# A change to a kernel

A Trainium2 kernel in raw Bass. Each change is traced through the code before it is run; then its result is given, and at the end why.

## The inputs

From the reference program:

~~~python
D_MODEL = 1024
BATCH = 1
SEQ = 512
DEPTH = 2
HEAD_DIM = 64
RET_HEADS = 8
DIL_HEADS = 8
SB_HEADS = D_MODEL // HEAD_DIM
RET_WIDTH = RET_HEADS * HEAD_DIM
DIL_WIDTH = DIL_HEADS * HEAD_DIM
SB_WIDTH = SB_HEADS * HEAD_DIM
HYB_IN = 4 * RET_WIDTH + 3 * DIL_WIDTH
D_FF = 2816
BLOCK = 128
RET_CHUNK = 128
RET_ROPE_THETA = 10000.0
ROPE_THETA = 500000.0
ROPE_DIM = HEAD_DIM // 4
DILATED_PATTERNS = ((128, 1), (512, 4), (2048, 16))
NORM_EPS = 1e-6
GN_EPS = 1e-5
N_EVEN = (DEPTH + 1) // 2
N_ODD = DEPTH // 2
MIX_WIDTH = D_MODEL
POOL_WIDTH = D_MODEL // 2
POOL_WINDOWS = (2, 4, 8, 16)
POOL_GROUPS = len(POOL_WINDOWS)
POOL_GC = POOL_WIDTH // POOL_GROUPS
NSA_HEADS = (MIX_WIDTH - POOL_WIDTH) // HEAD_DIM
KV_GROUPS = 2
HEADS_PER_GROUP = NSA_HEADS // KV_GROUPS
N_BRANCH = 3
CMP_LEN = 32
CMP_STRIDE = 16
SEL_LEN = 64
SEL_TOPN = 16
WINDOW = 512
Q_BLOCK = 128
D_FF_2 = 4 * D_MODEL
ROPE_THETA_2 = 10000.0
EPS = 1e-6
NEG = -1e30
FORCED_SCORE = 1e4
def setup_inputs(seed=0):
    out = dict(first_inputs(seed))
    for name, value in second_inputs(seed + 1).items():
        if name != "x":
            out[name + "_2"] = value
    return out
def setup_inputs(seed=0):
    import zlib
    import numpy as np
    out = dict(_drawn_inputs(seed))
    spreads = {}
    factors = {'ffn1_norm': 3.903,
     'ffn2_norm': 5.185,
     'ret_gn': 6.666,
     'final_norm': 2.67,
     'b_mod_2': 2.736,
     'norm1_2': 6.794,
     'q_norm_2': 8.0,
     'k_norm_2': 8.0}
    for name, (base, spread) in spreads.items():
        noise = np.random.default_rng([zlib.crc32(name.encode()), seed]).standard_normal(out[name].shape)
        drawn = base * np.exp(spread * noise) if base else spread * noise
        out[name] = __import__('jax').numpy.asarray(drawn.astype(out[name].dtype))
    for name, factor in factors.items():
        out[name] = (out[name] * factor).astype(out[name].dtype)
    return out
~~~

## The kernel

This version passes the check below. Parts that the changes do not touch are left out, as marked.

~~~python
from contextlib import ExitStack
import numpy as np
import concourse.bass as bass
from concourse import mybir
P = 128
SEQ = 512
D = 1024
KC = D // P
TB = SEQ // P
HD = 64
DEPTH = 2
D_FF = 2816
D_FF_2 = 4096
RET_W = 512
SLAB = 2048
# ... lines 16 to 30 left out
    at = 0
# ... lines 32 to 48 left out
        self.slab = 0
# ... lines 50 to 52 left out
        self.norm = 0
        self.hnorms = 0
        self.order = range(KC)
        self.fresh = False
        self.pending_split = None
# ... lines 58 to 60 left out
        self.deferred = False
# ... lines 62 to 88 left out
def hybrid_stack_kernel(nc, A, out, stop=None):
    def slab_cols(w, c0, c1):
        return ("cols", w, c0, c1)
    phases = []
# ... lines 93 to 160 left out
        phases = phases[:stop]
# ... lines 162 to 167 left out
    with ExitStack() as ctx:
# ... lines 169 to 178 left out
        xT = sb("xT", [P, KC, SEQ])
        raw = sb("raw", [P, 2, SLAB])
        w_hi = sb("w_hi", [P, 2, SLAB], F32R)
        w_lo = sb("w_lo", [P, 2, SLAB], F32R)
        h_at = place[0]
        h_hi = sb("h_hi", [P, KC, SEQ], F32R)
        h_lo_at = place[0]
        h_lo = sb("h_lo", [P, KC, SEQ], F32R)
# ... lines 187 to 192 left out
        nbuf = sb("nbuf", [P, 2, SEQ])
        rstd = sb("rstd", [P, SEQ])
# ... lines 195 to 198 left out
        mods = sb("mods", [P, DEPTH * 48])
# ... lines 200 to 203 left out
        rcol = sb("rcol", [P, TB])
# ... lines 205 to 209 left out
        hn_r = act[:, 4:6].rearrange("p a t -> p (a t)").rearrange("p (w d) -> p w d", d=HD)
        gn_r = scr[:, 0:2].rearrange("p a t -> p (a t)").rearrange("p (w d) -> p w d", d=HD)
        hn_rk = act[:, 6].rearrange("p (w d) -> p w d", d=HD)
        cm_s = sb("cm_s", [P, 2, 32])
        pool_w = rstd[:, :].rearrange("p (g d) -> p g d", g=4)
        w2 = sb("w2", [P, 2, HD])
        hid = sb("hid", [P, 2, 32])
        k_cmp = sb("k_cmp", [P, 2, 32])
        v_cmp = sb("v_cmp", [P, 2, 4 * HD])
        p_cmp = nbuf[:, :, :].rearrange("p a t -> p (a t)").rearrange("p (i h n) -> p i h n", i=TB, h=8)
        assert place[0] <= 229368, place[0]
        ps = ctx.enter_context(nc.psum_tensor("ps", [P, 8, SEQ], F32))
        mod_rows = nc.dram_tensor("mod_rows", (DEPTH * 6, D), F32, kind="Internal").ap()
        def C(name, lo=0, n=None):
            at, width = CONST_COLS[name]
            return consts[:, at + lo:at + (width if n is None else lo + n)]
        def PR(name, i, n=1):
            at, _ = PARAM_COLS[name]
            return params[:, at + i:at + i + n]
        s = {}
# ... lines 230 to 236 stand in the diff
            "att_y", "sb_z", "sb_abs", "sb_e", "sb_ln", "sb_sp", "sb_msk", "sb_sum",
            "sb_cut", "sb_a", "sb_exp", "sb_o", "sb_y", "pl_sum", "pl_tail", "pl_x", "pl_mm", "gate_t",
            "gate_sig", "cm_w", "cm_kp", "cm_h", "cm_act", "cm_o", "cm_k", "kd_copy", "cb_s", "cb_sm",
            "cb_sub", "cb_exp", "cb_t", "cb_pt", "cb_mix", "cb_o", "cb_w", "cb_y", "nh_mm", "nh_t", "nh_v", "oq_hi", "oq_lo", "oq_mm", "oq_x", "mod_silu", "mod_mul", "mod_add", "mod_red",
            "mod_row", "mod_col", "mod_bias", "gmod_one", "gmod_done", "stored", "dve_chain", "act_chain",
# ... lines 242 to 252 left out
        def split_hi(eng, i, e):
            eng.wait_ge(w_loaded[e % 2], i * 16 + (32 - 16 * (e % 2)))
            if not isinstance(i, int) or i >= 2:
                eng.wait_ge(s["slab_used"], i - 1)
            eng.copy(w_hi[:, e % 2], raw[:, e % 2]).then_inc(s["w_hi_done"], 1)
        def split_lo(eng, i, e):
            eng.wait_ge(s["w_hi_done"], i + 1)
            eng.tensor_tensor(w_lo[:, e % 2], raw[:, e % 2], w_hi[:, e % 2].bitcast(F32),
                              ALU.subtract).then_inc(s["w_lo_done"], 1)
        def part_hi(eng, i, part, parts):
            if part == 0:
                eng.wait_ge(w_loaded[i % 2], i * 16 + (32 - 16 * (i % 2)))
                eng.wait_ge(s["slab_used"], i - 1)
            cols = slice(part * SLAB // parts, (part + 1) * SLAB // parts)
            ins = eng.copy(w_hi[:, i % 2, cols], raw[:, i % 2, cols])
            if part == parts - 1:
                ins.then_inc(s["w_hi_done"], 1)
        def part_lo(eng, i, part, parts):
            if part == 0:
                eng.wait_ge(s["w_hi_done"], i + 1)
            cols = slice(part * SLAB // parts, (part + 1) * SLAB // parts)
            ins = eng.tensor_tensor(w_lo[:, i % 2, cols], raw[:, i % 2, cols], w_hi[:, i % 2, cols].bitcast(F32), ALU.subtract)
            if part == parts - 1:
                ins.then_inc(s["w_lo_done"], 1)
        def step_range(c, n, last):
            return n if not last else max(n - 2, 0)
        def run_steps(eng, c, n, last, step):
            full = n if not last else max(n - 2, 0)
            first_then_pairs(eng, 0, full, lambda j, e: step(j, e, True))
            for j in range(full, n):
                step(j, j, False)
        def update_order(c):
# ... lines 285 to 301 stand in the diff
            for _ in range(n):
                pe.matmul(ps[:, bank], h_hi[:, 7, 0:P], h_hi[:, 7], start=True, stop=True)
        def keep_warm_by_weights(pe, c, n):
# ... lines 305 to 320 stand in the diff
                               start=True, stop=True)
            mm.then_inc(s["bcast_done"], 1)
# ... lines 323 to 332 stand in the diff
            c.slab += 1
            c.proj += 1
        def pe_proj(pe, c, n, kind):
            if n == 0:
                return
# ... lines 338 to 343 left out
            def step(j, e):
# ... lines 345 to 348 left out
                bank = 4 + 2 * ((q0 + e) % 2)
                if kind == "G":
                    wbuf, hbuf = (w_hi, w_lo), (h_hi, h_lo)
                    for k in range(KC):
                        for m, (a, b) in enumerate(THREE):
                            mm = pe.matmul(ps[0:24, bank], wbuf[a][:, (s0 + e) % 2, k * 256:k * 256 + 24], hbuf[b][:, k],
                                           start=(k == 0 and m == 0), stop=(k == KC - 1 and m == 2))
                    mm.then_inc(s["slab_used"], 1)
                    return
                if kind == "T":
                    proj_piece_T(pe, s0 + e, bank, 0, False)
# ... lines 360 to 362 left out
                wbuf, hbuf = (w_hi, w_lo), (h_hi, h_lo)
# ... lines 364 to 373 left out
                mm.then_inc(s["slab_used"], 1)
# ... lines 375 to 382 left out
        def dense_T(pe, c, n):
            for _ in range(n):
# ... lines 385 to 387 left out
                bank = 4 + 2 * (c.proj % 2)
                wbuf, hbuf = (w_hi, w_lo), (h_hi, h_lo)
                for piece in range(2):
                    for k in range(KC):
                        at = k * 256 + piece * P
                        for m, (a, b) in enumerate(THREE):
                            mm = pe.matmul(ps[:, bank + piece], wbuf[a][:, c.slab % 2, at:at + P], hbuf[b][:, k],
                                           start=(k == 0 and m == 0), stop=(k == KC - 1 and m == 2))
                            if piece == 1 and k == KC - 1 and m == 2:
                                mm.then_inc(s["slab_used"], 1)
# ... lines 398 to 400 left out
        def pe_next_half(pe, c):
            wbuf, hbuf = (w_hi, w_lo), (h_hi, h_lo)
            for j, kind in enumerate("TTVVTT"):
                pe.wait_ge(s["w_lo_done"], c.slab + 1)
                e = c.slab % 2
                for part in range(2):
                    p = 2 * j + part
                    bank = 6 + p % 2
# ... lines 409 to 415 left out
                    for t in (0,) if kind == "T" else (2 * part, 2 * part + 1):
                        for k in range(KC):
                            for m, (a, b) in enumerate(THREE):
                                first, final = k == 0 and m == 0, k == KC - 1 and m == 2
# ... lines 420 to 427 left out
                                if ticks == 48:
                                    mm.then_inc(s["slab_used" if part else "nh_mm"], 1)
# ... lines 430 to 435 left out
        def pe_out_half(pe, c, banks=(2, 3)):
            nb = len(banks)
            wbuf, hbuf = (w_hi, w_lo), (h_hi, h_lo)
            for d in range(KC):
# ... lines 440 to 445 left out
                for k in range(4):
                    at = k * SEQ + (d % 4) * P
                    for m, (a, b) in enumerate(THREE):
                        mm = pe.matmul(ps[:, banks[d % nb]], wbuf[a][:, c.slab % 2, at:at + P], hbuf[b][:, 4 + k],
                                       start=(k == 0 and m == 0), stop=(k == 3 and m == 2))
                        if k == 3 and m == 2:
                            mm.then_inc(s["slab_used" if d % 4 == 3 else "oq_mm"], 1)
# ... lines 453 to 458 left out
        def pe_outp(pe, c, n, after="act"):
            s0, r0 = c.slab, c.outp
            wbuf, abuf = (w_hi, w_lo), (a_hi, a_lo)
# ... lines 462 to 502 left out
            mm.then_inc(s["slab_used"], 1)
            def step(j, e):
# ... lines 505 to 508 left out
                mm.then_inc(s["slab_used"], 1)
            first_then_pairs(pe, 1, n - 1, step)
            begin(n - 1)
            for d in update_order(c):
                products(n - 1, 0, d, False, False)
                mm = products(n - 1, 1, d, False, True)
                mm.then_inc(s["slab_used" if d == update_order(c)[-1] else "bank_done"], 1)
# ... lines 516 to 519 left out
        def beside_proj(eng, c, n, last, step_work, split, a_split=None):
# ... lines 521 to 537 left out
        def a_split_hi(eng, c, j, e, ahead=0):
            if not isinstance(j, int) or j >= 2:
                eng.wait_ge(s["slab_used"], j + (c.slab - 1))
# ... lines 541 to 543 left out
            eng.copy(a_hi[:, (c.outp + e) % 2].rearrange("p (a t) -> p a t", a=2), src).then_inc(s["a_hi_done"], 1)
        def a_split_lo(eng, c, j, e, ahead=0):
# ... lines 546 to 551 left out
        def beside_outp(eng, c, n, last, split, a_split, begun):
# ... lines 553 to 563 left out
            def step(j, e, more, ahead):
                eng.wait_ge(s["slab_used"], j + (s0 + 1))
# ... lines 566 to 569 left out
            full = n - 2
# ... lines 571 to 576 left out
        def pe_rope(pe, c, xs, rot):
            for i, (x, o) in enumerate(xs):
# ... lines 579 to 581 left out
                pe.matmul(o, C(rot), x, start=True, stop=True).then_inc(s["rope_rot"], 1)
            c.rope += len(xs)
        def dve_rope(eng, c, xs, cos, sin, tmp):
            for i, (x, o) in enumerate(xs):
# ... lines 586 to 590 left out
                eng.tensor_tensor(xc, x, C(cos, 0, width), ALU.mult).then_inc(s["rope_cos"], 1)
                eng.wait_ge(s["rope_rot"], n + 1)
                eng.tensor_tensor(xs_, o, C(sin, 0, width), ALU.mult).then_inc(s["rope_sin"], 1)
                eng.wait_ge(s["rope_cos"], n + 1)
# ... lines 595 to 611 left out
        def dve_hn_factor(eng, c, m, w, col, upto=None, eps=EPS):
# ... lines 613 to 634 left out
        def qk_rows(h):
            return slice((h % 2) * HD, (h % 2) * HD + HD)
# ... lines 637 to 652 left out
        def pe_attention(pe, c, spec, pool=None):
# ... lines 654 to 656 left out
            for i in range(-1, n + 1):
# ... lines 658 to 683 left out
                if i >= 1:
# ... lines 685 to 689 left out
                    for o in range(2):
                        mm = pe.matmul(ps[qk_rows(o), o_bank(ag), I * P:], spec["v"](br, 2 * hp + o, I),
                                       pT[o][:, 4 * I * P:(3 * I + 4) * P], start=(I == 3), stop=(I == 0),
                                       skip_group_check=True)
# ... lines 694 to 706 left out
        def act_attention(eng, c, spec, hook):
            n = 4 * len(spec["pairs"])
            parts = spec["parts"]
            eng.preload_act_table_set("exp_and_others")
            for i in range(-1, n + 1):
# ... lines 712 to 732 left out
                if i >= 0 and i % 4 == 3:
                    ag = c.attg + i // 4
                    eng.wait_ge(s["att_r"], ag + 1)
                    eng.copy(nbuf[:, ag % 2], ps[:, r_bank(ag)]).then_inc(s["att_rc"], 1)
# ... lines 737 to 746 left out
        def dve_attention(eng, c, spec, hook, gain):
            n = 4 * len(spec["pairs"])
            n_mm = c.oq // 4 * 3
            for i in range(n + 2):
# ... lines 751 to 791 left out
                for d in range(KC):
                    if half_unit(spec, d) != i - 1:
                        continue
                    if d % 4 == 3:
                        eng.wait_ge(s["slab_used"], c.slab + d // 4 + 1)
# ... lines 797 to 809 left out
        def link(eng, ins, also=None):
# ... lines 811 to 817 left out
        def _(sp):
# ... lines 819 to 822 left out
            def load(n, fill):
                s0 = c.slab
                lo = min(max(0, 2 - s0), n)
                for j in range(lo):
                    load_slab(sp, s0 + j, s0 + j, lambda dst: fill(dst, j))
                    if s0 + j == 0:
                        sp.dma_start(xT[:, :, :], A["xT"]).then_inc(s["in_loaded"], 16)
                    elif s0 + j == 1:
                        sp.dma_start(consts[:, :], A["consts"]).then_inc(s["consts_loaded"], 16)
# ... lines 832 to 834 left out
            for pi, ph in enumerate(phases):
# ... lines 836 to 881 left out
                elif ph[0] == "rope" and not decays_asked:
                    decays_asked = True
                    sp.wait_ge(s["x_ready"], KC * sum(q[0] == "outp" for q in phases[:pi]))
                    sp.dma_start(scr[:, 0:8], A["decays"].rearrange("h p t -> p h t")).then_inc(s["dec_loaded"], 16)
                elif ph[0] == "nsa_pre" and ph[2] == 0:
                    l = ph[1]
                    before = phases[:pi]
                    sp.wait_ge(s["x_ready"], KC * sum(q[0] == "outp" or q[2:] == ("final",) for q in before))
                    for g in range(2):
                        rows_g = slice(g * HD, g * HD + HD)
                        sp.dma_start(scr[rows_g, 4:12].rearrange("p a t -> p (a t)").rearrange("p (b l o) -> p b l o", b=2, l=CMP_LEN),
                                     A["cmp_w1_2"][l].rearrange("b (l d) o -> d b l o", d=HD)).then_inc(s["cm_w"], 16)
                        sp.dma_start(w2[rows_g], A["cmp_w2_2"][l].rearrange("b d o -> d b o")).then_inc(s["cm_w"], 16)
                    sp.wait_ge(s["h_lo_done"], KC * sum(q[0] == "norm" and q[2] != "final" for q in before))
                    sp.dma_start(pool_w, A["pool_w_2"][l].rearrange("g c d -> c g d")).then_inc(s["cm_w"], 16)
            sp.wait_ge(s["x_ready"], KC * sum(ph[0] == "outp" or ph[2:] == ("final",) for ph in phases))
            sp.dma_start(out, xT[:, :, :]).then_inc(s["stored"], 16)
# ... lines 899 to 923 left out
        def slab_rope(c, j):
            bank = 4 + 2 * ((c.proj - 1) % 2)
            return [(act[:, 8 + j + 4 * a], ps[:, bank + a]) for a in range(2)]
        def last_turn(c):
            bank = 4 + 2 * ((c.proj - 1) % 2)
# ... lines 929 to 982 left out
        def beside_projection(eng, c, ph, last, split, mine, name, next_ph=None, only=None):
            for i in range(len(ph[2])) if only is None else [only]:
                eng.wait_ge(s["slab_used"], c.slab + 1)
                bank = 4 + 2 * (c.proj % 2)
# ... lines 987 to 990 left out
                if ph[0] == "projG":
                    if mine == 0:
                        eng.copy(gates_T, ps[0:24, bank]).then_inc(s[name], 1)
# ... lines 994 to 996 left out
                elif not c.deferred:
                    dst, src = evac_projection(ph, i, bank, mine)
                    (eng.copy if mine == 0 else eng.tensor_copy)(dst, src).then_inc(s[name], 1)
                elif ph[0] in ("projT", "retention") and mine == 1:
                    eng.wait_ge(s["rstd_done"], c.norm)
                    for piece in range(2):
                        dst, src = evac_projection(ph, i, bank, piece)
                        scale = ph[4] if ph[0] == "projT" and ph[4] is not None and i < 2 else 1.0
                        ins = eng.scalar_tensor_tensor(dst, src, scale, rstd[:, :], ALU.mult, ALU.mult)
                    ins.then_inc(s[name], 1)
                elif ph[0] == "projV" and mine == 0:
                    eng.wait_ge(s["rstd_done"], c.norm)
                    for b in range(TB):
                        dst, src = evac_projection(ph, i, bank, b // 2)
# ... lines 1011 to 1022 left out
        def _(pe):
            c = Cursor()
            pe.wait_ge(s["in_loaded"], 32)
            for ph in phases:
                if ph[0] == "norm":
                    c.norm += 1
                    c.hnorms += ph[2] != "final"
# ... lines 1030 to 1040 stand in the diff
                elif ph[0] == "proj":
                    pe_proj(pe, c, len(ph[2]), "T")
                elif ph[0] == "projT":
                    pe_proj(pe, c, len(ph[2]) - c.begun, "T")
                    c.begun = 0
# ... lines 1046 to 1088 left out
                elif ph[0] == "group_norm":
                    step = ph[1]
                    if step == 0:
                        pe.wait_ge(s["ret_copy"], 4)
                        for g in (0, 1):
                            pe.matmul(ps[:, g], C("bones"), act[:, g], start=True, stop=True).then_inc(s["ret_mean"], 1)
                    elif step == 1:
                        pe_hn_sum(pe, c, [nbuf[:, 0], nbuf[:, 1]], 0)
                        pe.wait_ge(s["ret_cen"], 2)
                        for g in (2, 3):
                            pe.matmul(ps[:, g - 2], C("bones"), act[:, g], start=True, stop=True).then_inc(s["ret_mean"], 1)
# ... lines 1100 to 1113 left out
                elif ph[0] == "stick":
# ... lines 1115 to 1125 left out
                    def sb_z(v):
# ... lines 1127 to 1138 left out
                        for o in range(2):
                            pe.matmul(sb_bank(u, o)[:, 0:SEQ - J * P], act[qk_rows(o), k_at + pair, J * P:(J + 1) * P],
                                      act[qk_rows(o), q_at + pair, J * P:], start=True, stop=True).then_inc(s["sb_z"], 1)
                    def sb_a(v):
# ... lines 1143 to 1148 left out
                        for o in range(2):
                            mm = pe.matmul(sb_bank(u, o)[:, 0:W], C("neg_tri"), sb_sp(u, o), start=False, stop=(J == 3),
                                           skip_group_check=True)
# ... lines 1152 to 1232 left out
                elif ph[0] == "nsa_pre":
# ... lines 1234 to 1274 left out
                    elif step == 4:
# ... lines 1276 to 1280 left out
                        pe_hn_sum(pe, c, [nbuf[:, 0], nbuf[:, 1]], 0)
# ... lines 1282 to 1292 left out
        def _(eng):
# ... lines 1294 to 1297 left out
            eng.activation(c_act[:, :], PR("c", 0, KC), ACT.Silu).then_inc(s["mod_silu"], 1)
            c.pending_split = lambda: split_hi(eng, 1, 1)
            for pi, ph in enumerate(phases):
                last = pi == last_slabs
                if ph[0] == "norm":
                    n = c.norm
                    c.deferred = ph[2] is None
                    for i, k in enumerate(c.order):
                        if c.outs:
# ... lines 1307 to 1322 stand in the diff
                        for i, k in enumerate(c.order):
                            eng.wait_ge(s["h_full"], KC * (c.hnorms - 6) + i + 1)
                            at = ph[2][0] * 48 + ph[2][1] * KC + k
                            eng.activation(h_hi[:, k], nbuf[:, i % 2], ACT.Identity, bias=mods[:, at:at + 1]
                                           ).then_inc(s["h_hi_done"], 1)
                    c.norm += 1
                    c.hnorms += ph[2] != "final"
                    if ph[2] == "final":
                        c.outs += 1
                        c.order = range(KC)
                elif ph[0] == "proj":
                    def work(j, e, bank, split):
                        q = c.proj + e
                        eng.wait_ge(s["slab_used"], j + (c.slab + 1))
# ... lines 1337 to 1342 left out
                        else:
                            eng.wait_ge(s["evac_dve"], j + (c.proj - 1))
                            eng.activation(stage[:, q % 2].rearrange("p (a t) -> p a t", a=2), ps[:, bank:bank + 2],
                                           ACT.Relu).then_inc(s["evac_act"], 1)
                    n = len(ph[2])
                    c.relus = c.proj - c.swiglus
                    beside_proj(eng, c, n, last, work, split_hi, a_split_hi)
# ... lines 1350 to 1355 stand in the diff
                    c.outs += 1
                    if c.pending_split and phases[pi + 1:] and phases[pi + 1][0] == "proj":
                        c.pending_split()
                        c.pending_split = None
                elif ph[0] in ("projT", "projV", "projG"):
# ... lines 1361 to 1365 left out
                elif ph[0] == "group_norm":
# ... lines 1367 to 1371 left out
                    if step in (0, 1):
                        if step == 1:
                            eng.wait_ge(s["hn_sum"], 1)
                        for i in range(2):
                            g = 2 * step + i
                            eng.wait_ge(s["ret_cen"], g + 1)
                            eng.activation(nbuf[:, i], act[:, g], ACT.Square).then_inc(s["hn_sq"], 1)
                elif ph[0] == "dilated":
                    wait_projections(eng, c)
                    c.base = 16
                    def hook(i):
                        if 2 <= i < 6:
                            eng.wait_ge(s["ret_y"], i - 1)
                            eng.copy(h_hi[:, 2 + i], act[:, i - 2]).then_inc(s["oq_hi"], 1)
# ... lines 1386 to 1389 left out
                elif ph[0] == "stick":
# ... lines 1391 to 1396 left out
                    def sb_logs(v):
# ... lines 1398 to 1402 left out
                        if half and J == 3 and v == 4:
                            eng.wait_ge(s["slab_used"], s0)
# ... lines 1405 to 1424 left out
                    for v in range(16):
# ... lines 1426 to 1428 left out
                        if half == 0:
                            for p in nh_ended(v):
                                if 4 <= p < 8:
                                    if p == 4:
                                        eng.wait_ge(s["gmod_done"], DEPTH)
                                    if p % 2:
                                        eng.wait_ge(s["slab_used"], s0 + p // 2 + 1)
# ... lines 1436 to 1444 left out
                        else:
                            if v == 1:
                                eng.wait_ge(s["slab_used"], s0)
                                split_hi(eng, s0 + 1, s0 + 1)
                            if v in (2, 3):
                                for g in (2 * v - 4, 2 * v - 3):
                                    eng.copy(h_hi[:, 4 + g], act[:, g]).then_inc(s["oq_hi"], 1)
# ... lines 1452 to 1463 left out
                elif ph[0] == "nsa":
                    l = ph[1]
                    wait_projections(eng, c)
                    for half in range(2):
                        eng.wait_ge(s["cb_sub"], 2 * l + half + 1)
                        p = p_cmp[:, 2 * half:2 * half + 2, :, 0:N_CMP]
                        eng.activation(p, p, ACT.Exp, scale=HD ** -0.5).then_inc(s["cb_exp"], 1)
                    beside_projection(eng, c, ph[3], last, split_hi, 0, "evac_act")
                    for g in range(2):
                        eng.wait_ge(s["cb_t"], 2 * l + g + 1)
                        eng.copy(scr[:, 4 + g], ps[:, 2 + g]).then_inc(s["cb_pt"], 1)
                    for j in range(2):
                        eng.wait_ge(s["cb_mix"], 4 * l + 3 + j)
                        eng.copy(act[:, 6 + j], ps[:, 6 + j]).then_inc(s["cb_y"], 1)
                    c.base = 4
                    def hook(i):
                        if 4 <= i < 8:
                            g = i - 4
                            eng.wait_ge(s["pl_mm"], 4 * l + g + 1)
                            eng.mul(h_hi[:, 4 + g], ps[:, 2 + g % 2], PR("pool_scale", 4 * l + g)).then_inc(s["oq_hi"], 1)
# ... lines 1484 to 1487 left out
                elif ph[0] == "nsa_pre":
                    l, step = ph[1:]
                    def squares(chunk):
                        eng.wait_ge(s["evac_act"], c.proj)
                        eng.wait_ge(s["evac_dve"], c.proj)
                        for i in range(2):
                            eng.activation(nbuf[:, i], act[:, chunk + i], ACT.Square).then_inc(s["hn_sq"], 1)
                    if step == 0:
                        squares(17)
                    elif step == 1:
# ... lines 1498 to 1503 left out
                        eng.activation(gates[:, :, :], ps[:, 1, 0:TB * 24].rearrange("p (b n) -> p b n", b=TB), ACT.Sigmoid).then_inc(s["gate_sig"], 1)
                    elif step == 2:
# ... lines 1506 to 1508 left out
                        eng.copy(k_compressed, ps[:, 2, 64:64 + N_CMP]).then_inc(s["cm_k"], 1)
                        eng.activation(k_cmp[:, 1, 0:N_CMP], ps[:, 2, 64:64 + N_CMP], ACT.Square).then_inc(s["hn_sq"], 1)
# ... lines 1511 to 1521 left out
                    elif step == 6:
                        eng.wait_ge(s["rope_done"], 16 + 7 * (l + 1))
                        for g in range(2):
                            eng.copy(k_cmp[(1 - g) * HD:(2 - g) * HD, 1, 0:N_CMP],
                                     k_cmp[g * HD:(g + 1) * HD, 0, 0:N_CMP]).then_inc(s["kd_copy"], 1)
        @block.gpsimd
        def _(eng):
# ... lines 1529 to 1573 left out
            eng.wait_ge(s["consts_loaded"], 16)
# ... lines 1575 to 1604 left out
        def _(eng):
# ... lines 1606 to 1608 left out
            c.pending_split = lambda: split_lo(eng, 1, 1)
            def scale(g, bank):
                dve_hn_scale(eng, c, act[:, g], ps[:, bank], PR("ret_gn", g))
# ... lines 1612 to 1614 left out
            for pi, ph in enumerate(phases):
                last = pi == last_slabs
                if ph[0] == "norm":
                    n = c.norm
                    c.deferred = ph[2] is None
                    if c.deferred:
                        def low(i, k):
                            eng.wait_ge(s["h_hi_done"], KC * c.hnorms + i + 1)
                            eng.scalar_tensor_tensor(h_lo[:, k], xT[:, k], PR("norms", ph[1] * KC + k),
                                                     h_hi[:, k].bitcast(F32), ALU.mult, ALU.subtract
                                                     ).then_inc(s["h_lo_done"], 1)
                        for i, k in enumerate(c.order):
                            if c.pending:
                                c.pending(i)
                            if i:
                                low(i - 1, c.order[i - 1])
                        low(KC - 1, c.order[KC - 1])
                    elif c.pending:
                        for i in range(KC):
                            c.pending(i)
# ... lines 1635 to 1645 stand in the diff
                    link(eng, eng.tensor_tensor(u, ms, y, ALU.mult), "norm_chain")
                    link(eng, eng.tensor_tensor(u, u, y, ALU.mult), "norm_chain")
                    link(eng, eng.tensor_scalar(u, u, -0.5, 1.5, ALU.mult, ALU.add), "norm_chain")
                    link(eng, eng.tensor_tensor(rcol[:, :], y, u, ALU.mult), "norm_chain")
                    if ph[2] == "final":
                        eng.wait_ge(s["rstd_done"], n + 1)
                        for k in range(KC):
                            eng.scalar_tensor_tensor(xT[:, k], xT[:, k], PR("norms", ph[1] * KC + k), rstd[:, :],
                                                     ALU.mult, ALU.mult).then_inc(s["x_ready"], 1)
                        c.outs += 1
                        c.order = range(KC)
# ... lines 1657 to 1662 stand in the diff
                            k = c.order[i]
                            if i >= 2:
                                eng.wait_ge(s["h_lo_done"], KC * m + i - 1)
                            eng.scalar_tensor_tensor(nbuf[:, i % 2], xT[:, k], gmod[:, l, part // 3, k:k + 1], rstd[:, :],
                                                     ALU.mult, ALU.mult).then_inc(s["h_full"], 1)
                        def low(i):
                            k = c.order[i]
                            at = l * 48 + part * KC + k
                            eng.wait_ge(s["h_hi_done"], KC * m + i + 1)
                            eng.scalar_tensor_tensor(h_lo[:, k], nbuf[:, i % 2], mods[:, at:at + 1],
                                                     h_hi[:, k].bitcast(F32), ALU.add, ALU.subtract
                                                     ).then_inc(s["h_lo_done"], 1)
                        full(0)
                        for i in range(KC):
# ... lines 1677 to 1682 stand in the diff
                    def work(j, e, bank, split):
                        q = c.proj + e
                        st = stage[:, q % 2]
                        if ph[1] == "swiglu":
                            eng.wait_ge(s["slab_used"], j + (c.slab + 1))
                            eng.tensor_tensor(st[:, 0:SEQ], ps[:, bank], rstd[:, :], ALU.mult).then_inc(s["gate_normed"], 1)
                            eng.tensor_tensor(st[:, SEQ:], ps[:, bank + 1], rstd[:, :], ALU.mult).then_inc(s["up_normed"], 1)
# ... lines 1690 to 1704 left out
                    if c.deferred:
                        eng.wait_ge(s["rstd_done"], c.norm)
# ... lines 1707 to 1709 left out
                elif ph[0] == "outp":
# ... lines 1711 to 1716 left out
                    def update(i, ph=ph, order=c.order, base=base, slabs=c.slab):
# ... lines 1718 to 1725 left out
                        else:
                            eng.wait_ge(s["slab_used"], slabs)
# ... lines 1728 to 1804 left out
                elif ph[0] == "stick":
# ... lines 1806 to 1813 left out
                    def sb_softplus(v):
# ... lines 1815 to 1820 left out
                        for o in range(2):
                            eng.wait_ge(s["sb_sp"], 2 * u + o + 1)
                            diag = sb_sp(u, o)[:, 0:P]
                            eng.tensor_tensor(diag, diag, C("strict"), ALU.mult).then_inc(s["sb_msk"], 1)
# ... lines 1825 to 1835 left out
                    def sb_cut(v):
                        u = u0 + v
                        for o in range(2):
                            eng.wait_ge(s["sb_exp"], 2 * u + o + 1)
                            w = sb_w(u, o, P)
                            eng.tensor_tensor(w, w, C("strict"), ALU.min).then_inc(s["sb_cut"], 1)
# ... lines 1842 to 1844 left out
                    def next_half_T(p):
                        if p % 2:
                            eng.wait_ge(s["slab_used"], (s0 - 6 if half else s0) + p // 2 + 1)
# ... lines 1848 to 1852 left out
                    def out_part(d):
                        if d % 4 == 3:
                            eng.wait_ge(s["slab_used"], s0 + d // 4 + 1)
# ... lines 1856 to 2001 left out
def constants():
    t = np.zeros((P, N_CONST), np.float32)
    def put(name, value):
        at, width = CONST_COLS[name]
# ... lines 2006 to 2043 left out
    end = np.minimum(np.arange(32), N_CMP - 1) * CMP_STRIDE + CMP_LEN - 1
    put("cos_cmp", by_partition(np.cos, 32, 10000.0, end, 1.0))
    put("sin_cmp", by_partition(np.sin, 32, 10000.0, end, 0.0))
    seen = (np.arange(32)[None, None, :] * CMP_STRIDE + CMP_LEN - 1 <= p[:, None, None] + P * np.arange(TB)[None, :, None])
    seen &= np.arange(32)[None, None, :] < N_CMP
    put("mask_cmp", np.where(seen, 0.0, NEG).reshape(P, TB * 32))
    head = 1.0 / np.minimum(np.arange(16)[None, :] + 1, np.array(POOL_WINDOWS)[:, None])
    put("pool_head", np.broadcast_to(head.reshape(1, 64), (P, 64)))
    put("head_cols", (p[:, None] // HD == np.arange(2)[None, :]) / HD)
    return t
def decays():
    h = np.arange(8, dtype=np.float32)
    log_g = np.log((1.0 - 2.0 ** (-5.0 - h)).astype(np.float32)).astype(np.float64)
    dist = np.arange(SEQ)[None, None, :] - np.arange(P)[None, :, None]
    t = np.where(dist >= 0, np.exp(np.maximum(dist, 0) * log_g[:, None, None]), 0.0) * HD ** -0.5
    return np.ascontiguousarray(t.astype(np.float32))
def lay_out(inputs):
    a = {n: np.ascontiguousarray(inputs[n]) for n in WEIGHTS}
    a["xT"] = np.ascontiguousarray(inputs["x"].reshape(SEQ, KC, P).transpose(2, 1, 0))
    cols = []
    def column(v):
        cols.append(np.asarray(v).reshape(-1, P).T)
    for l in range(DEPTH):
        for name in ("ffn1_norm", "mix_norm", "ffn2_norm"):
            column(inputs[name][l])
    column(inputs["final_norm"])
# ... lines 2070 to 2076 stand in the diff
    column(inputs["pool_scale_2"])
    for l in range(DEPTH):
        column(np.tile(inputs["q_norm_2"][l], 2))
    for l in range(DEPTH):
        column(np.tile(inputs["k_norm_2"][l], (1, 2)))
    cols.append(np.tile(inputs["cmp_pe_2"].transpose(3, 0, 1, 2).reshape(HD, -1), (2, 1)))
    a["params"] = np.ascontiguousarray(np.concatenate(cols, axis=1))
# ... lines 2084 to 2088 left out
def kernel(**inputs):
# ... lines 2090 to 2098 left out
    return np.ascontiguousarray(r.results[0]["out_T"].transpose(2, 1, 0)).reshape(1, SEQ, D)
~~~

## The check

Each version is built for the chip and then run in the instruction-level simulator with its race detector on. The run must end, and the outputs must be finite and agree with the reference within bounds. A version can fail by a data race, a semaphore race, a deadlock, NaN or inf, wrong values, a read of memory that it has not written, or a refusal by the build. The simulator fills memory that was never written with NaN and refuses most reads of bytes that still belong to an earlier tile.

## Change 1, to the kernel above

~~~diff
--- before.py
+++ after.py
@@ -230,7 +230,7 @@
         for name in [
             "in_loaded", "consts_loaded", "bank_done", "bcast_done", "gate_normed", "norm_chain", "w_hi_done",
             "w_lo_done", "slab_used", "evac_act", "evac_dve", "a_hi_done", "a_lo_done", "up_normed", "x_ready",
-            "sq_done", "ssq_done", "rms_done", "rstd_done", "h_full", "h_hi_done", "h_lo_done", "rope_cos",
+            "sq_done", "sums_done", "sums_copied", "ssq_done", "rms_done", "rstd_done", "h_full", "h_hi_done", "h_lo_done", "rope_cos",
             "rope_rot", "rope_sin", "rope_done", "hn_sq", "hn_sum", "hn_ms", "hn_rms", "hn_chain", "hn_bcast",
             "hn_done", "dec_loaded", "ret_s", "ret_p", "ret_o", "ret_copy", "ret_mean", "ret_cen", "ret_gate",
             "ret_y", "att_s", "att_max", "att_exp", "att_t", "att_pt", "att_o", "att_rec", "att_r", "att_rc", "att_w",
@@ -285,17 +285,13 @@
             b = 4 + 2 * (c.proj % 2)
             return [0, b, b + 1] + [d for d in range(1, KC) if d not in (b, b + 1)]
         THREE = ((0, 0), (0, 1), (1, 0))
-        def proj_piece_T(pe, e, bank, piece, inc, ks=range(KC), before=None, after=None):
+        def proj_piece_T(pe, e, bank, piece, inc):
             wbuf, hbuf = (w_hi, w_lo), (h_hi, h_lo)
-            for i, k in enumerate(ks):
-                if before:
-                    before(i)
+            for k in range(KC):
                 for n, (a, b) in enumerate(THREE):
                     at = k * 256 + piece * P
                     mm = pe.matmul(ps[:, bank], wbuf[a][:, e % 2, at:at + P], hbuf[b][:, k],
-                                   start=(i == 0 and n == 0), stop=(i == KC - 1 and n == 2))
-                if after:
-                    after(i)
+                                   start=(k == 0 and n == 0), stop=(k == KC - 1 and n == 2))
             if inc:
                 mm.then_inc(s["slab_used"], 1)
         def keep_warm(pe, bank, n=1):
@@ -305,16 +301,22 @@
             pe.wait_ge(s["w_lo_done"], c.slab + 1)
             for _ in range(n):
                 pe.matmul(ps[:, 2], w_hi[:, c.slab % 2, 0:P], w_hi[:, c.slab % 2, 0:SEQ], start=True, stop=True)
-        def pe_stats(pe, c, i):
-            n = c.norm - 1
-            pe.wait_ge(s["sq_done"], KC * n + i + 1)
+        def pe_sums(pe, c, j):
+            if c.norm == 1 and j == 0:
+                pe.wait_ge(s["consts_loaded"], 16)
+            pe.wait_ge(s["sq_done"], KC * (c.norm - 1) + (4, 4, 6, 8)[j])
+            for o in range(2):
+                mm = pe.matmul(ps[qk_rows(o), 1], C("ones")[:, 0:HD], act[:, 2 * j + o], start=(j == 0), stop=(j == 3),
+                               skip_group_check=True)
+            if j == 3:
+                mm.then_inc(s["sums_done"], 1)
+        def pe_fold(pe, c):
+            pe.wait_ge(s["sums_copied"], c.norm)
             for b in range(TB):
-                mm = pe.matmul(ps[:, 0, b:b + 1], nbuf[:, i % 2, b * P:(b + 1) * P], PR("col_d", 0),
-                               start=(i == 0 and b == 0), stop=(i == KC - 1 and b == TB - 1), skip_group_check=True)
+                mm = pe.matmul(ps[:, 0, b:b + 1], rstd[:, b * P:(b + 1) * P], PR("col_d", 0),
+                               start=(b == 0), stop=(b == TB - 1), skip_group_check=True)
             mm.then_inc(s["ssq_done"], 1)
         def pe_bcast(pe, c):
-            if c.norm == 1:
-                pe.wait_ge(s["consts_loaded"], 16)
             pe.wait_ge(s["norm_chain"], 6 * c.norm)
             for b in range(TB):
                 mm = pe.matmul(ps[:, 1, b * P:(b + 1) * P], rcol[:, b:b + 1].to_broadcast([P, P]), C("ident"),
@@ -323,10 +325,23 @@
         def pe_first_proj(pe, c):
             pe.wait_ge(s["w_lo_done"], c.slab + 1)
             bank = 4 + 2 * (c.proj % 2)
-            stats = (lambda i: pe_stats(pe, c, i)) if c.deferred else None
-            proj_piece_T(pe, c.slab, bank, 0, False, c.order,
-                         lambda i: pe.wait_ge(s["h_lo_done"], KC * (c.hnorms - 1) + i + 1), stats)
-            proj_piece_T(pe, c.slab, bank + 1, 1, True)
+            wbuf, hbuf = (w_hi, w_lo), (h_hi, h_lo)
+            for i, k in enumerate(c.order):
+                pe.wait_ge(s["h_lo_done"], KC * (c.hnorms - 1) + max(i, 1) + 1)
+                for piece in range(2):
+                    at = k * 256 + piece * P
+                    for n, (a, b) in enumerate(THREE):
+                        mm = pe.matmul(ps[:, bank + piece], wbuf[a][:, c.slab % 2, at:at + P], hbuf[b][:, k],
+                                       start=(i == 0 and n == 0), stop=(i == KC - 1 and n == 2))
+                if i == KC - 1:
+                    mm.then_inc(s["slab_used"], 1)
+                if c.deferred and i == 0:
+                    for j in range(3):
+                        pe_sums(pe, c, j)
+                elif c.deferred and i == 2:
+                    pe_sums(pe, c, 3)
+                elif c.deferred and i == 5:
+                    pe_fold(pe, c)
             if c.deferred:
                 pe_bcast(pe, c)
             c.fresh = False
@@ -1030,11 +1045,15 @@
                     c.deferred = ph[2] is None
                     c.fresh = ph[2] != "final"
                     if not c.deferred:
-                        for i in range(KC):
-                            pe_stats(pe, c, i)
-                        keep_warm_by_weights(pe, c, 8)
+                        for j in range(3):
+                            pe_sums(pe, c, j)
+                        keep_warm_by_weights(pe, c, 4)
+                        pe_sums(pe, c, 3)
+                        keep_warm_by_weights(pe, c, 3)
+                        pe_fold(pe, c)
+                        keep_warm_by_weights(pe, c, 9)
                         pe_bcast(pe, c)
-                        keep_warm_by_weights(pe, c, 6)
+                        keep_warm_by_weights(pe, c, 12)
                     if ph[2] == "final":
                         c.outs += 1
                         c.order = range(KC)
@@ -1307,16 +1326,19 @@
                             eng.wait_ge(s["x_ready"], KC * (c.outs - 1) + i + 1)
                         if c.deferred:
                             eng.mul(h_hi[:, k], xT[:, k], PR("norms", ph[1] * KC + k)).then_inc(s["h_hi_done"], 1)
-                        if i >= 2:
-                            eng.wait_ge(s["ssq_done"], KC * n + i - 1)
-                        elif c.hnorms:
-                            eng.wait_ge(s["h_lo_done"], KC * c.hnorms)
-                        eng.activation(nbuf[:, i % 2], xT[:, k], ACT.Square).then_inc(s["sq_done"], 1)
-                    if c.pending_split:
+                        eng.activation(act[:, i], xT[:, k], ACT.Square).then_inc(s["sq_done"], 1)
+                    parts = c.pending_split and not c.deferred and ph[2] != "final"
+                    if c.pending_split and not parts:
                         c.pending_split()
-                        c.pending_split = None
+                    c.pending_split = None
+                    eng.wait_ge(s["sums_done"], n + 1)
+                    eng.copy(rstd[:, :], ps[:, 1]).then_inc(s["sums_copied"], 1)
+                    if parts:
+                        part_hi(eng, c.slab + 1, 0, 2)
                     eng.wait_ge(s["norm_chain"], 6 * n + 1)
                     eng.activation(small[:, 52:56], small[:, 48:52], ACT.Sqrt).then_inc(s["rms_done"], 1)
+                    if parts:
+                        part_hi(eng, c.slab + 1, 1, 2)
                     eng.wait_ge(s["bcast_done"], n + 1)
                     eng.copy(rstd[:, :], ps[:, 1]).then_inc(s["rstd_done"], 1)
                     if ph[2] not in (None, "final"):
@@ -1350,6 +1372,8 @@
                     if ph[1] == "swiglu":
                         c.swiglus += n
                 elif ph[0] == "outp":
+                    if pi + 1 < len(phases) and phases[pi + 1][0] in ("norm", "mods"):
+                        eng.preload_act_table_set("sqrt_and_others")
                     beside_outp(eng, c, ph[3], last, split_hi, a_split_hi, ph[5])
                     c.base = 0
                     c.order = update_order(c)
@@ -1635,11 +1659,12 @@
                     c.pending = None
                     if n == 0:
                         eng.wait_ge(s["consts_loaded"], 16)
-                    if c.pending_split:
+                    parts = c.pending_split and not c.deferred and ph[2] != "final"
+                    if c.pending_split and not parts:
                         c.pending_split()
-                        c.pending_split = None
+                    c.pending_split = None
                     ms, y, u = small[:, 48:52], small[:, 52:56], small[:, 56:60]
-                    eng.wait_ge(s["ssq_done"], KC * (n + 1))
+                    eng.wait_ge(s["ssq_done"], n + 1)
                     link(eng, eng.tensor_scalar(ms, ps[:, 0, 0:TB], EPS, None, ALU.add), "norm_chain")
                     eng.wait_ge(s["rms_done"], n + 1)
                     link(eng, eng.reciprocal(y, y), "norm_chain")
@@ -1657,6 +1682,8 @@
                     elif not c.deferred:
                         m = c.hnorms
                         l, part = ph[2]
+                        if parts:
+                            part_lo(eng, c.slab + 1, 0, 2)
                         eng.wait_ge(s["rstd_done"], n + 1)
                         eng.wait_ge(s["gmod_done"], l + 1)
                         def full(i):
@@ -1677,6 +1704,8 @@
                             if i + 1 < KC:
                                 full(i + 1)
                             low(i)
+                        if parts:
+                            part_lo(eng, c.slab + 1, 1, 2)
                     c.norm += 1
                     c.hnorms += ph[2] != "final"
                 elif ph[0] == "proj":
@@ -2070,7 +2099,7 @@
     for l in range(DEPTH):
         column(inputs["norm1_2"][l])
         column(inputs["norm2_2"][l])
-    cols.append(np.full((P, 1), 1.0 / D, np.float32))
+    cols.append(np.where(np.arange(P)[:, None] % HD == 0, 1.0 / D, 0.0).astype(np.float32))
     column(inputs["ret_gn"])
     column(inputs["c_2"])
     column(inputs["b_mod_2"])
~~~

### Trace

1. Inventory, in diff order.
 - Semaphores `sums_done` and `sums_copied` are added.
 - `proj_piece_T` loses its order and hooks.
 - `pe_stats` (nbuf into bank 0) becomes `pe_sums` (`act[:, 0:8]` into bank 1) and `pe_fold` (`rstd` into bank 0). The `consts_loaded` wait moves.
 - `pe_first_proj` interleaves banks `bank` and `bank + 1`.
 - The PE norm phase interleaves sums, the fold and `keep_warm_by_weights` (bank 2).
 - ACT squares go to `act[:, i]`. The `ssq_done` and `h_lo_done` waits go, a bank 1 to `rstd` copy comes, and the split is cut in two.
 - ACT preloads the sqrt set before `beside_outp`.
 - DVE waits `ssq_done` at n + 1 and splits the low half in two.
 - `col_d` becomes 1/D at partitions 0 and 64 only.

2. Arithmetic. For j = 0..3 and o = 0, 1 the stationary is `C("ones")[:, 0:HD]`, [128, 64], and the moving operand is `act[:, 2*j+o]`, [128, 512]. Rows 0–63 of bank 1 get the column sums of squares 0, 2, 4, 6; rows 64–127 those of 1, 3, 5, 7. The fold multiplies by `col_d`, so out[t] = (row 0 + row 64)/1024, which is the mean square. Squares sit at position i, not k, but all eight are summed. The values agree, given that `ones` holds 1.0 in at least 64 columns; its table is left out.

3. Do the two halves of bank 1 clear each other? Both use `start=(j == 0)`. The Trainium skill's PSUM page states that the bits are cleared per bank and per 32-partition quadrant written. Rows 0–63 are quadrants 0 and 1, rows 64–127 quadrants 2 and 3, so the groups are independent. In the fold only b = 0 starts; columns 1..3 find clear bits and overwrite. Both are right.

4. Does the earlier write of bank 1 meet the DVE's read of the output projection there? `update_order` gives [0, 4, 5, 1, 2, 3, 6, 7] for b = 4 and [0, 6, 7, 1, 2, 3, 4, 5] for b = 6. Bank 1 is index 3 in both. `pe_sums` with j = 0 waits for `(4, 4, 6, 8)[0]` = 4 squares. Square index 3 follows the wait `x_ready` at KC*(outs-1)+4, so the update has read bank 1. That first 4, where 2 squares would feed the matmuls, closes it.

5. Bank 2 under `keep_warm_by_weights(pe, c, 4)`, now before the last sums: j = 2 has waited for 6 squares, hence six updates. Bank 2 is index 4 in both orders, already read. Bank 0 is index 0 and the fold comes after all eight squares.

6. The first projection's banks are indices 1 and 2. At i = 0 PE now writes both. Its wait is `max(i, 1) + 1` = 2 for h_lo. DVE runs pending(0), pending(1), low(0), pending(2), low(1). The second h_lo increment therefore follows pending(2), which read `bank + 1`. With a plain i + 1 it would have been open. For i = 1 the wait is 2, for i = 7 it is 8; each chunk is ready when used. `slab_used` is raised once, on piece 1's last matmul.

7. The deferred norm's wait chain. PE at i = 0 needs two h_lo; DVE needs h_hi; ACT needs only x_ready, since its per-square wait on PE is gone. PE then needs squares 4 and 6, at i = 2 square 8, and at i = 5 `sums_copied`. ACT finishes its loop, runs the pending split (needing `slab_used` only for slabs before the present one), waits `sums_done`, and copies. DVE finishes the lows and its split, then waits `ssq_done`. PE folds after i = 5, and i = 6, 7 need h_lo 7 and 8, already on DVE's path. No cycle.

8. Counts. `ssq_done` rises once per norm, matching n + 1; `sums_done` and `sums_copied` likewise with `c.norm` on PE, already incremented. The first norm's constants wait sits in `pe_sums` at j = 0, before the first use of `ones` and before `ident`. `in_loaded` at 32 still precedes the fold's use of params.

9. `rstd` now holds the sums first. Earlier readers are DVE projections, or DVE's modulated and final norms. ACT has waited for all eight x_ready of the latest update, and those increments follow the old reads on DVE, so the early copy is safe. `pool_w` aliases `rstd`, and its matmuls feed the projection that x_ready follows. PE's fold reads `rstd`, then `bcast_done` follows the fold on PE before ACT rewrites it. Bank 1 is rewritten by the broadcast after `norm_chain` 6, which depends on the fold, which depends on the copy. Ordered throughout.

10. `act[:, 0:8]` as scratch. Old readers feeding an output projection precede x_ready, except that square 0 waits only for the first update; the update itself waits for output-projection slabs, whose operands came from those reads. New writers after the norm: DVE's projection evacuation waits `slab_used` at c.slab + 1, raised after the sums in PE order; ACT's own is in its queue after `sums_done`. One remaining question is the GpSimd modulation work, lines left out, running beside early norms. Its scratch is unseen. Retention and `group_norm` write act 0..3 without a printed `gmod_done` wait, whereas the stick phase has one. That suggests the low chunks are free of it but does not prove it.

11. Removed `h_lo_done` wait. It guarded nbuf against the previous norm's low reads. The squares no longer write nbuf, so nothing needs it. In a non-deferred norm `full(0)` and `full(1)` write nbuf; earlier uses are older phases behind x_ready, and `full(i)` for i >= 2 keeps its h_lo wait.

12. Split in parts. ACT does half 0 after the copy and half 1 after Sqrt; only part 1 raises `w_hi_done`. DVE waits for c.slab + 2 in `part_lo` part 0, after all six `norm_chain` links, so Sqrt is not held up by it. Columns are 0:1024 and 1024:2048, covering SLAB. The wait formulas match `split_hi` with i = c.slab + 1. PE's warm-up needs only slab c.slab, the other buffer. That the pending slab is c.slab + 1 rests on lines left out; the initial `split_hi(eng, 1, 1)` has that form. `low` needs h_hi, which ACT produces after `rstd_done`, with part 1 already issued. No hang is visible.

13. The preload only loads a table set; `copy` is filler in every set by the Trainium skill's ScalarE page. New matmul operands are SBUF, outputs 512 fp32 columns in one bank and start partitions 0 and 64, legal. The second `copy` reads PSUM on ACT, legal.

14. Weighing. No fault was followed to a failure. The riskiest new access is the early bank 1 write beside the pending updates, closed by `(4, 4, 6, 8)[j]` with bank 1 at index 3. Residual doubt lies in unseen users of `act`, `ones` and `col_d`. The forecast is a pass.

Verdict before the run: it passes the check (chance of passing: 82 in 100).

### Result

The version passed the check. It also gave the right result on a Trainium2 chip.

## Why change 1 passed

A near version read memory that it had not written, or went out of bounds:

~~~text
RuntimeError: Attempt to read data for sbuf tensor consts_63 (id: 20) accessed memory that's uninitialized
~~~

From that version to this one:

~~~diff
--- before.py
+++ after.py
@@ -303,4 +303,6 @@
                 pe.matmul(ps[:, 2], w_hi[:, c.slab % 2, 0:P], w_hi[:, c.slab % 2, 0:SEQ], start=True, stop=True)
         def pe_sums(pe, c, j):
+            if c.norm == 1 and j == 0:
+                pe.wait_ge(s["consts_loaded"], 16)
             pe.wait_ge(s["sq_done"], KC * (c.norm - 1) + (4, 4, 6, 8)[j])
             for o in range(2):
@@ -316,6 +318,4 @@
             mm.then_inc(s["ssq_done"], 1)
         def pe_bcast(pe, c):
-            if c.norm == 1:
-                pe.wait_ge(s["consts_loaded"], 16)
             pe.wait_ge(s["norm_chain"], 6 * c.norm)
             for b in range(TB):
~~~

The easiest place to break is the first norm's first use of `consts`. The old `pe_stats` multiplied squares by `PR("col_d", 0)`, from `params`, and the first printed norm use of `consts` on PE was `C("ident")` in `pe_bcast`, behind `pe.wait_ge(s["consts_loaded"], 16)` there. The new `pe_sums` takes `C("ones")[:, 0:HD]` as its stationary operand, before the fold and before `pe_bcast`.

Its other wait, `sq_done`, only shows that squares of `xT` exist. The `consts` DMA is a later one, issued at `s0 + j == 1`, with its own semaphore. The near version kept the wait in `pe_bcast`, so PE could read `ones` before that DMA had landed; the message names the tensor, `consts_63`, as uninitialized. The message does not name the instruction; the `pe_sums` matmul is the likely reader, since only the place of the wait differs.

Here `if c.norm == 1 and j == 0:` puts the wait ahead of that matmul, and PE's later reads, `ident` included, follow it in program order. The deciding rule is the skill's DMA page: only the full completion increment shows that the data has landed. The simulator's refusal is how the near version showed it.

The trace in hindsight. The forecast was right. Step 8 decided it: "sits in `pe_sums` at j = 0, before the first use of `ones` and before `ident`". The near version shows what happens without that. The last step named a different riskiest access, bank 1 beside the pending updates; its count holds, since bank 1 is index 3 in both orders and j = 0 waits for 4 squares.

Step 2's contents of `ones`, step 7's pending split, step 10's GpSimd scratch and step 12's pending slab rested on left-out lines. The pass, with a right result on the chip, settles those doubts for this version's values and found no conflict; the unseen lines themselves remain unread.

To carry over. When a change makes an engine use a loaded constant earlier than before, check that the wait on that constant's own DMA semaphore moves ahead of the new first use. A wait on another engine's compute, here `sq_done`, does not cover it when that engine had waited neither for the load nor for any DMA issued after it, directly or through another engine.
